# A change to a kernel

A Trainium2 kernel in raw Bass. Each change is traced through the code before it is run; then its result is given, and at the end why.

## The inputs

From the reference program:

~~~python
D_MODEL = 2048
BATCH = 1
SEQ = 256
DEPTH = 2
GRID_W = 64
CTX_LEN = 256
D_MLSTM = D_MODEL // 2
N_MLSTM_HEADS = 4
MLSTM_HEAD_DIM = D_MLSTM // N_MLSTM_HEADS
MLSTM_CHUNK = 64
QK_CONV = 3
N_DIR = 2
D_POOL = D_MODEL - D_MLSTM
POOL_WINDOWS = (2, 4, 8, 16)
N_POOL_GROUPS = len(POOL_WINDOWS)
POOL_GROUP_DIM = D_POOL // N_POOL_GROUPS
N_GATE = 2 * N_DIR * N_MLSTM_HEADS
N_IN_EVEN = 5 * D_MLSTM + N_GATE + 2 * D_POOL
EVEN_SPLITS = (D_MLSTM, 2 * D_MLSTM, 3 * D_MLSTM, 4 * D_MLSTM, 5 * D_MLSTM,
               5 * D_MLSTM + N_GATE, 5 * D_MLSTM + N_GATE + D_POOL)
D_SGU = D_MODEL
N_SGU_HEADS = 8
SGU_HEAD_DIM = D_SGU // N_SGU_HEADS
SGU_CHUNK = 128
N_IN_ODD = 3 * D_SGU
N_EVEN = (DEPTH + 1) // 2
N_ODD = DEPTH // 2
DEEPNORM_ALPHA = (2.0 * DEPTH) ** 0.25
DEEPNORM_BETA = (8.0 * DEPTH) ** -0.25
LN_EPS = 1e-5
DEPTH_2 = 1
N_MEM = 256
RET_HEADS = 8
RET_QK_DIM = 128
RET_V_DIM = 256
D_RET_QK = RET_HEADS * RET_QK_DIM
D_RET_V = RET_HEADS * RET_V_DIM
def setup_inputs(seed=0):
    out = dict(first_inputs(seed))
    for name, value in second_inputs(seed + 1).items():
        if name != "x":
            out[name + "_2"] = value
    return out
def setup_inputs(seed=0):
    import zlib
    import numpy as np
    out = dict(_drawn_inputs(seed))
    spreads = {}
    factors = {'ctx': 5.785,
     'c_ctx': 3.019,
     'ada_b': 4.972,
     'conv_qk': 4.685,
     'b_igate': 200.0,
     'b_fgate': 2.854,
     'mh_norm_g': 8.0,
     'pool_scale': 8.0,
     'sgu_ln_g': 8.0,
     'sgu_ln_b': 8.0,
     'b_sp': 7.042,
     'norm_mix_w_2': 7.474,
     'ret_gn_w_2': 8.0,
     'rnn_conv_b_2': 8.0,
     'rg_b_a_2': 38.954,
     'rg_b_x_2': 29.124,
     'norm_xa_w_2': 8.0,
     'norm_mem_w_2': 8.0,
     'norm_ffn_w_2': 19.94,
     'ffn_conv_b_2': 39.084,
     'final_norm_w_2': 20.14}
    for name, (base, spread) in spreads.items():
        noise = np.random.default_rng([zlib.crc32(name.encode()), seed]).standard_normal(out[name].shape)
        drawn = base * np.exp(spread * noise) if base else spread * noise
        out[name] = __import__('jax').numpy.asarray(drawn.astype(out[name].dtype))
    for name, factor in factors.items():
        out[name] = (out[name] * factor).astype(out[name].dtype)
    return out
~~~

## The kernel

This version passes the check below. Parts that the changes do not touch are left out, as marked.

~~~python
from contextlib import ExitStack
import numpy as np
import concourse.bass as bass
import concourse.mybir as mybir
F32 = mybir.dt.float32
F32R = mybir.dt.float32r
I32 = mybir.dt.int32
ALU = mybir.AluOpType
ACT = mybir.ActivationFunctionType
AX = mybir.AxisListType.X
P = 128
T = 256
D = 2048
DC = D // P
NCOL = 512
KU = 2
UNIT = KU * NCOL
RING = 4
MLSTM_H, MLSTM_D = 4, 256
POOL_G = 4
POOL_WINDOWS = (2, 4, 8, 16)
GRID_W = 64
SGU_H, SGU_CHUNK = 8, 128
RET_H, RET_QK, RET_V = 8, 128, 256
XA_H, XA_D = 4, 512
FF = 5632
# ... lines 27 to 32 stand in the diff
PI_BELOW = 3.1415925
PARAM_COLUMNS = [
# ... lines 35 to 41 stand in the diff
for _name, _n in PARAM_COLUMNS:
    COL[_name] = _at
# ... lines 44 to 74 stand in the diff
    Stage("mlstm_z", "w_mlstm_z", "F", 1, act=2, dve=1, ready=1),
    Stage("pool_z", "w_pool_z", "F", 1, act=2, dve=1, ready=1),
# ... lines 77 to 102 left out
    _s.ready = int(_s.ready)
# ... lines 104 to 107 left out
    ACT_DONE[_s.name], DVE_DONE[_s.name] = _a, _d
STAGE = {_s.name: _s for _s in STAGES}
# ... lines 110 to 116 stand in the diff
    ("ffn_norm", 1, 1, 0), ("ffn_pair", 0, 8, 8), ("final", 1, 1, 1),
]
BEFORE, AFTER = {}, {}
_c = dict(pe=0, act=0, dve=0)
for _name, *_n in SECTIONS:
    BEFORE[_name] = dict(_c)
    _c = {k: _c[k] + n for k, n in zip(("pe", "act", "dve"), _n)}
    AFTER[_name] = dict(_c)
PAIR = dict(mem=8, ctx=16, lat=24, even_out=28, sgu=36, odd_out=40, mix=48, ret_proj=52, rnn_proj=56, mix_out=60,
            xa=68, xa_o=72, ffn=80, ffn_down=91)
class Steps:
    def __init__(self, eng, own, sems):
        self.eng, self.own, self.sems, self.at, self.n = eng, own, sems, 0, 0
    def wait(self, **need):
        for k, n in need.items():
            self.eng.wait_ge(self.sems[k], BEFORE[SECTIONS[self.at][0]][k] + n)
    def done(self, instruction):
        instruction.then_inc(self.sems[self.own], 1)
        self.n += 1
    def end(self, name):
        assert SECTIONS[self.at][0] == name, (name, SECTIONS[self.at])
        before, after = BEFORE[name][self.own], AFTER[name][self.own]
# ... lines 139 to 142 left out
    def __init__(self):
        self.v, self.i, self.step = 0, None, 0
    def add(self, n=1):
# ... lines 146 to 150 left out
    before = [c.v for c, _ in counts]
# ... lines 152 to 161 left out
def build(nc, t):
    ctx = ExitStack()
    with ctx:
# ... lines 165 to 167 left out
        def sb(name, shape, dt=F32):
# ... lines 169 to 173 left out
        w_hi = sb("w_hi", [P, RING, KU, NCOL], F32R)
        w_lo = sb("w_lo", [P, RING, KU, NCOL], F32R)
        a_hi = sb("a_hi", [P, DC, T], F32R)
        a_lo = sb("a_lo", [P, DC, T], F32R)
# ... lines 178 to 180 left out
        def wk(name, shape, offset, dt=F32):
            assert offset + int(np.prod(shape[1:])) * 4 <= 88 * 1024, name
# ... lines 183 to 210 stand in the diff
        k_tok = wk("k_tok", [P, 2, 4 * MLSTM_D], h_tok_at)
        mask_at = h_tok_at + 8 * K
        mask = wk("mask", [P, 2, 2, T], mask_at)
        pool_mat = wk("pool_mat", [P, POOL_G, P], mask_at + 4 * K)
        pool_tok = wk("pool_tok", [P, 2, 1024], 32 * K)
        pool_feat = wk("pool_feat", [P, 8, T], 40 * K)
        pool_y = wk("pool_y", [P, 8, T], 32 * K)
        pool_w = wk("pool_w", [P, 8, T], state_at)
        sgu_tok = wk("sgu_tok", [P, 2, D], 32 * K)
        sgu_s = wk("sgu_s", [P, DC, T], 48 * K)
        w_sp = wk("w_sp", [P, SGU_H, P], 64 * K)
        b_sp = wk("b_sp", [P, SGU_H, P], 68 * K)
        row_sum = wk("row_sum", [P, SGU_H, P], 72 * K)
# ... lines 224 to 227 left out
        ang_i = wk("ang_i", [P, T], 87 * K, I32)
# ... lines 229 to 243 left out
        prm = sb("prm", [P, N_PARAM])
        ident = sb("ident", [P, P])
        ones = sb("ones", [P, P])
        pick = sb("pick", [4, 4, P])
        mod = sb("mod", [P, 96, 2])
# ... lines 249 to 262 left out
        msc = ctx.enter_context(nc.psum_tensor("msc", [P, 4, NCOL], F32))
        def flat(tile):
            return tile[:].rearrange("p a b -> p (a b)")
        def col(name, c):
            return prm[:, bass.ds(COL[name] + c, 1)]
        def acc_f(g):
            return acc[:, 2 * g:2 * g + 2, :].rearrange("p a b -> p (a b)")
        def sem(name):
            return ctx.enter_context(nc.semaphore(name))
        raw_landed = [sem(f"raw_landed{i}") for i in range(RING)]
        hi_done, lo_done, unit_used = sem("hi_done"), sem("lo_done"), sem("unit_used")
        acc_free, ada_free = sem("acc_free"), sem("ada_free")
# ... lines 275 to 287 stand in the diff
        @block.sync
        def _(sp):
            for q in range(4):
                nc.sync.dma_start(mem[:, 4 * q:4 * q + 4, :], t["mem"][:, 4 * q:4 * q + 4, :]).then_inc(mem_in[q], 16)
            nc.sync.dma_start(prm[:], t["params"]).then_inc(consts_in, 16)
            nc.sync.dma_start(ident[:], t["ident"]).then_inc(consts_in, 16)
            nc.sync.dma_start(ones[:], t["ones"]).then_inc(consts_in, 16)
# ... lines 295 to 308 stand in the diff
            for stage in STAGES:
# ... lines 310 to 320 stand in the diff
                if stage.name == "sgu_v":
                    sp.wait_ge(pe_step, AFTER["pool"]["pe"])
                    nc.sync.dma_start(w_sp[:], t["w_sp"]).then_inc(sgu_in, 16)
                    nc.sync.dma_start(b_sp[:], t["b_sp"]).then_inc(sgu_in, 16)
                if stage.name == "ret_k":
                    sp.wait_ge(dve_step, AFTER["angles"]["dve"])
                    nc.sync.dma_start(decay[:], t["decay"]).then_inc(ret_in, 16)
                if stage.name == "rnn_x":
                    sp.wait_ge(unit_used, used(STAGE["ret_proj"]))
                    nc.sync.dma_start(rg_w[:], t["rg_w"]).then_inc(rg_in, 16)
                if stage.name == "xa_q":
                    sp.wait_ge(pair_ready, PAIR["mix_out"])
                    sp.wait_ge(kv_stored[0], 16 * 5)
                    sp.wait_ge(kv_stored[1], 16 * 5)
                    nc.sync.dma_start(flat(xa_kf), t["mem_k"]).then_inc(xa_in, 16)
                    nc.sync.dma_start(flat(xa_vt), t["mem_v"]).then_inc(xa_in, 16)
                load(stage)
            sp.wait_ge(dve_step, AFTER["final"]["dve"])
            nc.sync.dma_start(t["out"], y_out[:]).then_inc(y_stored, 16)
            sp.wait_ge(y_stored, 16)
        @block.tensor
        def _(pe):
            steps = Steps(pe, "pe", step_sems)
            pe.sem_inc(unit_used, RING)
            pe.sem_inc(acc_free, 2)
            pe.sem_inc(ada_free, 3)
            def run(name, hi, lo, ready, batch=0, between=None):
                stage = STAGE[name]
# ... lines 349 to 368 stand in the diff
                            between()
                        if first:
                            pe.wait_ge(acc_free, i * 2 + (stage.g0 + g + 1))
                        if batch and g == 0 and KU * k % batch == 0:
                            pe.wait_ge(pair_ready, ready + KU * k // batch + 1)
                        pe.wait_ge(lo_done, i * stage.n + (u + 1 + RING))
                        for c in range(KU):
                            kc = KU * k + c
                            begin, end = first and c == 0, last and c == KU - 1
                            if stage.mode == "F":
                                for m in range(4):
# ... lines 380 to 382 left out
                                    pe.matmul(out, wh, hi[:, kc, :], start=(begin and m % 2 == 0), stop=False,
                                              skip_group_check=True)
                                    pe.matmul(out, wh, lo[:, kc, :], start=False, stop=False,
                                              skip_group_check=True)
                                    mm = pe.matmul(out, wl, hi[:, kc, :], start=False, stop=end,
                                                   skip_group_check=True)
# ... lines 389 to 396 left out
                        mm.then_inc(unit_used, 1)
# ... lines 398 to 415 left out
            steps.end("cond")
            steps.end("mem_pair")
# ... lines 418 to 444 stand in the diff
                        mm = pe.transpose(msc[:, 0, 8 * r + 4 * tt:8 * r + 4 * tt + 4],
# ... lines 446 to 490 stand in the diff
                d, h = divmod(r, 4)
                for j in range(2):
                    for kc in range(2):
                        pe.matmul(msc[:, 0, j * T:(j + 1) * T], kf[:, 2 * h + kc, j * P:(j + 1) * P],
                                  qf[:, 2 * h + kc, :], start=(j == 0 and kc == 0), stop=(kc == 1),
                                  skip_group_check=True)
# ... lines 497 to 641 left out
            for h in range(XA_H):
# ... lines 643 to 655 left out
                if h >= 1:
                    pe.wait_ge(pair_ready, PAIR["xa"] + h)
# ... lines 658 to 672 left out
        def walk(stage, i, split, epilogues, last=False):
# ... lines 674 to 681 stand in the diff
                for i in range(stage.iters):
                    yield i, i == stage.iters - 1
# ... lines 684 to 687 left out
        def _(act):
            steps = Steps(act, "act", step_sems)
            done, dve = Count(), Count()
            def split(stage, i, j):
                u = stage.u0 + j
                slot = u % RING
                act.wait_ge(raw_landed[slot], i * (stage.n // RING * 16) + 16 * (u // RING + 1))
                act.wait_ge(unit_used, i * stage.n + (u + 1))
                nc.scalar.copy(w_hi[:, slot], raw[:, slot]).then_inc(hi_done, 1)
# ... lines 697 to 715 stand in the diff
            both = flat(buf_a)
            def to_buffer(func, scale=1.0):
                def group(i, g):
                    nc.scalar.activation(both, acc_f(g), func, scale=scale).then_inc(acc_free, 1)
# ... lines 720 to 722 left out
            def to_slab(slab, func=ACT.Copy, scale=1.0):
                def group(i, g):
                    nc.scalar.activation(flat(slab)[:, bass.ds(i * (8 * T) + g * (4 * T), 4 * T)], acc_f(g), func,
                                         scale=scale).then_inc(acc_free, 1)
# ... lines 727 to 789 left out
            def store(dst, tokens):
                def group(i, g):
                    act.wait_ge(kv_stored[g], i * 16 + stored[g].v)
                    nc.scalar.copy(kv_stage[:, g, :], acc_f(g)).then_inc(acc_free, 1)
# ... lines 794 to 799 left out
                    nc.scalar.dma_start(out, src).then_inc(kv_stored[g], 16)
# ... lines 801 to 815 left out
            def values(i, g):
# ... lines 817 to 819 left out
                mm.then_inc(acc_free, 1)
# ... lines 821 to 850 stand in the diff
            steps.end("lat_gates")
            for r in range(8):
                d, h = divmod(r, 4)
                steps.wait(dve=3 * r + 1)
                for j in range(2):
                    mm = nc.scalar.activation(buf_b[:, j, :], buf_a[:, j, :], ACT.Exp,
                                              bias=columns[:, (4 + d) * 2 + j, h:h + 1])
# ... lines 858 to 1023 left out
        def _(dve):
# ... lines 1025 to 1027 left out
            def split(stage, i, j):
                u = stage.u0 + j
                slot = u % RING
                dve.wait_ge(hi_done, i * stage.n + (u + 1))
                vec.tensor_tensor(w_lo[:, slot], raw[:, slot], w_hi[:, slot].bitcast(F32),
                                  ALU.subtract).then_inc(lo_done, 1)
# ... lines 1034 to 1039 stand in the diff
                    group(i, g)
# ... lines 1041 to 1047 stand in the diff
                def group(i, g):
                    act_at.add(n)
# ... lines 1050 to 1056 left out
            def pair(hi, lo, make, name, before=None):
                def low(q):
                    steps.wait(act=q + 1)
                    vec.tensor_tensor(lo[:, 2 * q:2 * q + 2, :], buf_a[:, 2 * (q % 2):2 * (q % 2) + 2, :],
                                      hi[:, 2 * q:2 * q + 2, :].bitcast(F32), ALU.subtract).then_inc(pair_ready, 1)
# ... lines 1062 to 1081 left out
            def log1p(out, e, t1, t2):
                vec.tensor_scalar(t1, e, 2.0, None, ALU.add)
                dve.drain()
                vec.reciprocal(t1, t1)
                dve.drain()
                vec.tensor_tensor(t1, t1, e, ALU.mult)
                dve.drain()
                vec.tensor_tensor(t2, t1, t1, ALU.mult)
                dve.drain()
                vec.tensor_scalar(out, t2, 1.0 / 17, None, ALU.mult)
                for n in (15, 13, 11, 9, 7, 5, 3):
                    dve.drain()
                    vec.scalar_tensor_tensor(out, out, 1.0 / n, t2, ALU.add, ALU.mult)
                dve.drain()
                vec.scalar_tensor_tensor(out, out, 1.0, t1, ALU.add, ALU.mult)
                dve.drain()
                vec.tensor_scalar(out, out, 2.0, None, ALU.mult)
                dve.drain()
            dve.sem_inc(lo_done, RING)
# ... lines 1101 to 1131 left out
            vec.tensor_scalar(lam[:, 1, :], prm[:, COL["rg_b_a"]:COL["rg_b_a"] + 16], 0.5, None, ALU.mult)
            vec.tensor_scalar(lam[:, 2, :], prm[:, COL["rg_b_x"]:COL["rg_b_x"] + 16], 0.5, None, ALU.mult)
# ... lines 1134 to 1152 stand in the diff
            dve.wait_ge(unit_used, used(STAGE["mem_v"]))
            pair(a_hi, a_lo, modulate(ctx_x, 0, 1), "ctx_pair")
# ... lines 1155 to 1161 left out
                        vec.tensor_scalar(dst[:, m, :], src[:, m, :], col(name, c + 2 * n + m), col("ffn_conv_b", c + m),
                                          ALU.mult, ALU.add)
# ... lines 1164 to 1170 left out
            def conv_qk(first):
                def group(i, g):
                    wait_act()
                    ran(conv3(buf_b, buf_a, ("conv_qk", 16), first + 4 * g, True))
# ... lines 1175 to 1196 stand in the diff
                                       ALU.add, ALU.bypass)
                dve.drain()
# ... lines 1199 to 1205 stand in the diff
                dve.drain()
                vec.tensor_scalar(small[:, 0:2], small[:, 0:2], 0.0, None, ALU.max)
                dve.drain()
                for d in range(2):
                    end = T - 1 if d == 0 else 0
                    vec.tensor_tensor(small[:, 2 + d:3 + d], rows[:, 2 + d, end:end + 1], small[:, d:d + 1], ALU.add)
# ... lines 1212 to 1218 stand in the diff
            dve.wait_ge(act_done, ACT_DONE["ctx_v"])
            for r in range(8):
# ... lines 1221 to 1237 stand in the diff
                vec.tensor_tensor_scan(rows[:, 15, ::-1], rows[:, 5, ::-1], rows[:, 5, ::-1], small[:, 3:4], ALU.max, ALU.bypass)
                vec.tensor_copy(rows[:, 12:14, :], rows[:, 4:6, :])
                dve.drain()
                for d in range(2):
                    vec.tensor_scalar(rows[:, 6 + d, :], rows[:, 14 + d, :], small[:, 2 + d:3 + d], -1.0, ALU.subtract, ALU.mult)
                steps.done(vec.scalar_tensor_tensor(rows[:, 0:2, :], rows[:, 2:4, :], -1.0, rows[:, 14:16, :], ALU.mult,
# ... lines 1244 to 1250 stand in the diff
            num = flat(buf_a)
            for r in range(8):
# ... lines 1253 to 1424 left out
            vec.tensor_scalar(ang, pos, col("inv_freq", 0), None, ALU.mult)
# ... lines 1426 to 1564 left out
            def gate_and_value(i, g):
# ... lines 1566 to 1585 left out
                vec.tensor_tensor(flat(h_lo)[:, bass.ds(i * (4 * T), 4 * T)], flat(buf_c),
                                  flat(h_hi)[:, bass.ds(i * (4 * T), 4 * T)].bitcast(F32),
                                  ALU.subtract).then_inc(pair_ready, 1)
# ... lines 1589 to 1592 left out
                mm = vec.scalar_tensor_tensor(y_out[:, c, :], x[:, c, :], col("final_norm", c), rstd[:], ALU.mult, ALU.mult)
            steps.done(mm)
            steps.end("final")
def units(w):
    k, n = w.shape
    w = w.reshape(k // (KU * P), KU, P, n // NCOL, NCOL).transpose(3, 0, 2, 1, 4)
    return np.ascontiguousarray(w).reshape(-1, P, UNIT)
def chunks(a):
# ... lines 1601 to 1606 stand in the diff
    mask = np.where(seen, 0.0, -1e30).astype(np.float32)
    mask = mask.reshape(2, 2, P, T).transpose(2, 0, 1, 3)
    pool = np.zeros((P, POOL_G, P))
    for g, w in enumerate(POOL_WINDOWS):
        for row in range(P // GRID_W):
            for pos in range(GRID_W):
                lo, hi = max(pos - w // 2, 0), min(pos + (w - 1 - w // 2), GRID_W - 1)
# ... lines 1614 to 1623 left out
    return {
        "ident": np.eye(P, dtype=np.float32), "ones": np.ones((P, P), np.float32), "pick": pick,
        "mask": np.ascontiguousarray(mask), "pool_mat": pool.astype(np.float32), "decay": decay.astype(np.float32),
        "inv_freq": np.tile(freq.astype(np.float32), 2),
        "rot_sign": np.repeat(np.float32([-1.0, 1.0]), half),
# ... lines 1629 to 1636 stand in the diff
        "sgu_ln_b": i["sgu_ln_b"], "norm_mix": i["norm_mix_w_2"], "ret_gn": i["ret_gn_w_2"],
        "rnn_conv_w": i["rnn_conv_w_2"], "rnn_conv_b": i["rnn_conv_b_2"], "rg_b_a": i["rg_b_a_2"],
# ... lines 1639 to 1646 left out
    assert out["params"].shape == (P, N_PARAM)
# ... lines 1648 to 1663 stand in the diff
    out["w_even_out"] = units(i["w_out_even"][0])
# ... lines 1665 to 1670 left out
    first = 0
# ... lines 1672 to 1692 left out
    t["mem_k"] = nc.dram_tensor("mem_k", (P, DC * T), F32).ap()
    t["mem_v"] = nc.dram_tensor("mem_v", (P, 2 * D), F32).ap()
# ... lines 1695 to 1698 left out
~~~

## The check

Each version is built for the chip and then run in the instruction-level simulator with its race detector on. The run must end, and the outputs must be finite and agree with the reference within bounds. A version can fail by a data race, a semaphore race, a deadlock, NaN or inf, wrong values, a read of memory that it has not written, or a refusal by the build. The simulator fills memory that was never written with NaN and refuses most reads of bytes that still belong to an earlier tile.

## Change 1, to the kernel above

~~~diff
--- before.py
+++ after.py
@@ -27,6 +27,7 @@
 FC = FF // P
 ALPHA = float((2.0 * 2) ** 0.25)
 LN_EPS, GN_EPS, RMS_EPS = 1e-5, 1e-5, 1e-6
+GATE_UNITS = DC * P // UNIT
 VA = MLSTM_D + 1
 ROUND = 1.5 * 2 ** 23
 TWO_PI_PARTS = [6.28125, 0.0019350051879882812, 3.0199159795074593e-07]
@@ -35,7 +36,7 @@
     ("ada_b", 96), ("post_ln_g", 32), ("post_ln_b", 32), ("conv_qk", 48), ("mh_norm_g", 8), ("pool_scale", 8),
     ("sgu_ln_g", 16), ("sgu_ln_b", 16), ("norm_mix", 16), ("ret_gn", 16), ("rnn_conv_w", 64), ("rnn_conv_b", 16),
     ("rg_b_a", 16), ("rg_b_x", 16), ("rg_lambda", 16), ("norm_xa", 16), ("norm_mem", 16), ("norm_ffn", 16),
-    ("ffn_conv_w", 3 * 2 * FC), ("ffn_conv_b", 2 * FC), ("final_norm", 16), ("gate_bias", 16), ("inv_freq", 1), ("rot_sign", 1),
+    ("ffn_conv_w", 3 * 2 * FC), ("ffn_conv_b", 2 * FC), ("final_norm", 16), ("gate_bias", 1), ("inv_freq", 1), ("rot_sign", 1),
 ]
 COL = {}
 _at = 0
@@ -44,31 +45,30 @@
     _at += _n
 N_PARAM = _at
 class Stage:
-    def __init__(self, name, weights, mode, iters, group_units=DC // KU, first=0, ada=None, act=1, dve=0, ready=0):
-        self.name, self.weights, self.mode, self.iters, self.first = name, weights, mode, iters, first
-        self.group_units, self.ada = group_units, ada
+    def __init__(self, name, weights, mode, iters, group_units=DC // KU, ada=None, gate=False, act=1, dve=0, ready=0):
+        self.name, self.weights, self.mode, self.iters = name, weights, mode, iters
+        self.group_units, self.ada, self.gate = group_units, ada, gate
         self.act, self.dve, self.ready = act * 2, dve * 2, ready * 2
-        if ada is None:
-            self.kinds = [("w", g, k) for g in range(2) for k in range(group_units)]
-        else:
-            self.kinds = []
-            w = a = 0
-            for u in range(4 * 2 * group_units):
-                if u % 4 == 0:
-                    self.kinds.append(("w", w // group_units, w % group_units))
-                    w += 1
-                else:
-                    self.kinds.append(("a", a // group_units, a % group_units))
-                    a += 1
+        self.n_w = 2 * group_units
+        self.kinds = [("w", *divmod(n, group_units), (n + 1) % group_units == 0) for n in range(self.n_w)]
+        if ada is not None:
+            mixed = []
+            for n in range(self.n_w // 2):
+                a = [("a", *divmod(3 * n + m, DC // KU), (3 * n + m + 1) % (DC // KU) == 0) for m in range(3)]
+                mixed += [self.kinds[2 * n], a[0], self.kinds[2 * n + 1], a[1], a[2]]
+            self.kinds = mixed
+        if gate:
+            self.kinds += [("x", 0, k, k == GATE_UNITS - 1) for k in range(GATE_UNITS)]
         self.n = len(self.kinds)
         self.total = self.n * iters
+        assert iters == 1 or self.n % RING == 0
 STAGES = [
-    Stage("mem_k", "w_mem", "F", 2, ada=0, act=1),
-    Stage("mem_v", "w_mem", "T", 2, ada=12, act=1, first=128),
-    Stage("ctx_k", "w_k", "F", 1, act=2, dve=1),
-    Stage("ctx_v", "w_v", "T", 1, act=1),
-    Stage("lat_k", "w_k", "F", 1, act=2, dve=1),
-    Stage("lat_v", "w_v", "T", 1, act=1),
+    Stage("mem_k", "w_xa_k", "F", 2, ada=0),
+    Stage("mem_v", "w_xa_v", "T", 2, ada=6),
+    Stage("ctx_k", "w_k", "F", 1, ada=12, gate=True, act=2, dve=1),
+    Stage("ctx_v", "w_v", "T", 1, ada=15),
+    Stage("lat_k", "w_k", "F", 1, ada=18, gate=True, act=2, dve=1),
+    Stage("lat_v", "w_v", "T", 1, ada=21),
     Stage("lat_q", "w_q", "F", 1, act=2, dve=1),
     Stage("lat_o", "w_o", "T", 1, act=1, dve=1),
     Stage("pool_u", "w_pool_u", "T", 1, act=1),
@@ -110,7 +110,7 @@
 LAST = STAGES[-1]
 SECTIONS = [
     ("mem_norm", 1, 5, 4), ("cond", 0, 2, 2), ("mem_pair", 0, 8, 8), ("lam", 0, 1, 1), ("mod", 1, 0, 1),
-    ("ctx_pair", 0, 8, 8), ("ctx_gates", 13, 13, 12), ("lat_pair", 0, 8, 8), ("lat_gates", 3, 2, 4),
+    ("ctx_pair", 0, 8, 8), ("ctx_gates", 11, 12, 10), ("lat_pair", 0, 8, 8), ("lat_gates", 1, 2, 3),
     ("mlstm", 16, 8, 24), ("mh_norm", 2, 3, 2), ("pool", 4, 4, 0), ("ln0", 1, 1, 1), ("sgu_pair", 0, 8, 8),
     ("sgu_mix", 5, 2, 6), ("ln1", 1, 1, 1), ("mix_norm", 1, 5, 8), ("mix_pair", 0, 8, 8), ("angles", 0, 1, 2), ("retention", 20, 13, 10),
     ("rglru", 16, 36, 16), ("xa_norm", 1, 1, 0), ("xa_pair", 0, 8, 8), ("attention", 12, 12, 8),
@@ -183,28 +183,25 @@
             return place(name, shape, dt, work + offset)
         K = 1024
         mem = wk("mem", [P, DC, T], 0)
-        mod_rows = wk("mod_rows", [4, 96 * P], 16 * K)
-        cond_pair = wk("cond_pair", [P, DC, P], 64 * K, F32R)
+        mod_rows = wk("mod_rows", [4, 48 * P], 16 * K)
+        cond_pair = wk("cond_pair", [P, DC, P], 80 * K, F32R)
         kv_stage = wk("kv_stage", [P, 2, 2 * NCOL], 72 * K)
-        cond = wk("cond", [P, DC, 2], 80 * K)
-        cond_silu = wk("cond_silu", [P, DC, 2], 80 * K + 128)
+        cond = wk("cond", [P, DC, 2], 30 * K)
+        cond_silu = wk("cond_silu", [P, DC, 2], 30 * K + 128)
         square = wk("square", [P, DC, T], 32 * K)
         ctx_x = wk("ctx_x", [P, DC, T], 0)
         rows = wk("rows", [4, 16, T], 0)
-        gate_w = wk("gate_w", [P, DC, 16], 16 * K)
-        gate_hi = wk("gate_hi", [P, DC, 16], 17 * K, F32R)
-        gate_lo = wk("gate_lo", [P, DC, 16], 18 * K, F32R)
-        gates = wk("gates", [P, 2, 16], 19 * K)
-        columns = wk("columns", [P, 16, 4], 19 * K + 128)
-        small = wk("small", [4, 4], 19 * K + 512)
-        gate_tmp = wk("gate_tmp", [P, 4, 2, 8], 20 * K)
+        mod_rows2 = wk("mod_rows2", [4, 2, 3 * NCOL], 18 * K)
+        gate_tmp = wk("gate_tmp", [P, 5, T], 40 * K - 128)
+        columns = wk("columns", [P, 16, 4], 16 * K)
+        small = wk("small", [4, 4], 17 * K)
         b_hi = wk("b_hi", [P, DC, T], 0, F32R)
         b_lo = wk("b_lo", [P, DC, T], 16 * K, F32R)
-        kf = wk("kf", [P, 8, T], 32 * K)
-        qf = wk("qf", [P, 8, T], 40 * K)
-        va = wk("va", [P, 2, MLSTM_H, VA], 48 * K)
-        h_feat = wk("h_feat", [P, 8, T], 48 * K)
-        state_at = 48 * K + 2 * MLSTM_H * VA * 4
+        kf = wk("kf", [P, 8, T], 32 * K - 128)
+        qf = wk("qf", [P, 8, T], 40 * K - 128)
+        va = wk("va", [P, 2, MLSTM_H, VA], 48 * K - 128)
+        h_feat = wk("h_feat", [P, 8, T], 48 * K - 128)
+        state_at = 48 * K - 128 + 2 * MLSTM_H * VA * 4
         state = wk("state", [P, 8, 2, VA], state_at)
         h_tok_at = state_at + 16 * VA * 4
         h_tok = wk("h_tok", [P, 2, 4 * MLSTM_D], h_tok_at)
@@ -275,13 +272,14 @@
         act_done, dve_done, pair_ready = sem("act_done"), sem("dve_done"), sem("pair_ready")
         consts_in, x_in, cond_in = sem("consts_in"), sem("x_in"), sem("cond_in")
         mem_in = [sem(f"mem_in{q}") for q in range(4)]
-        ctx_in, gate_in, pool_in, sgu_in = sem("ctx_in"), sem("gate_in"), sem("pool_in"), sem("sgu_in")
+        ctx_in, pool_in, sgu_in = sem("ctx_in"), sem("pool_in"), sem("sgu_in")
         ret_in, rg_in, xa_in, mask_in = sem("ret_in"), sem("rg_in"), sem("xa_in"), sem("mask_in")
         kv_stored = [sem("kv_stored0"), sem("kv_stored1")]
         y_stored = sem("y_stored")
         pe_step, act_step, dve_step = sem("pe_step"), sem("act_step"), sem("dve_step")
         step_sems = dict(pe=pe_step, act=act_step, dve=dve_step)
         eps_set = sem("eps_set")
+        rows_turned = sem("rows_turned")
         block = ctx.enter_context(nc.Block())
         def used(stage):
             return RING + stage.u0 + stage.total
@@ -295,14 +293,17 @@
             nc.sync.dma_start(pick[:], t["pick"]).then_inc(consts_in, 16)
             nc.sync.dma_start(cond[:], t["cond"]).then_inc(cond_in, 16)
             nc.sync.dma_start(x[:], t["x"]).then_inc(x_in, 16)
-            nc.sync.dma_start(ang_i[:], t["positions"].partition_broadcast(P)).then_inc(ret_in, 16)
             def load(stage):
-                src = t[stage.weights]
                 for i in rounds(sp, stage.iters):
-                    for j in range(stage.n):
+                    for j, (kind, g, k, _) in enumerate(stage.kinds):
                         u = stage.u0 + j
                         sp.wait_ge(lo_done, i * stage.n + (u + 1))
-                        at_ = i * stage.n + (stage.first + j)
+                        if kind == "w":
+                            src, at_ = t[stage.weights], i * stage.n_w + (g * stage.group_units + k)
+                        elif kind == "a":
+                            src, at_ = t["w_ada"], i * (3 * DC // KU) + ((stage.ada + g) * (DC // KU) + k)
+                        else:
+                            src, at_ = t["w_gate"], k
                         nc.sync.dma_start(raw[:, u % RING].rearrange("p a b -> p (a b)"),
                                           src[bass.ds(at_, 1), :, :].rearrange("a p n -> p (a n)")
                                           ).then_inc(raw_landed[u % RING], 16)
@@ -310,11 +311,11 @@
                 if stage.name == "mem_v":
                     sp.wait_ge(pair_ready, PAIR["mem"])
                     nc.sync.dma_start(ctx_x[:], t["ctx"]).then_inc(ctx_in, 16)
-                if stage.name == "ctx_v":
-                    sp.wait_ge(pair_ready, PAIR["ctx"])
-                    nc.sync.dma_start(gate_w[:], t["gate_w"]).then_inc(gate_in, 16)
+                if stage.name == "lat_o":
+                    sp.wait_ge(unit_used, used(STAGE["lat_v"]))
                     nc.sync.dma_start(mask[:], t["mask"]).then_inc(mask_in, 16)
                     nc.sync.dma_start(pool_mat[:], t["pool_mat"]).then_inc(mask_in, 16)
+                    nc.sync.dma_start(ang_i[:], t["positions"].partition_broadcast(P)).then_inc(ret_in, 16)
                 if stage.name == "pool_u":
                     sp.wait_ge(pe_step, AFTER["mlstm"]["pe"])
                     nc.sync.dma_start(pool_w[:], t["pool_w"]).then_inc(pool_in, 16)
@@ -349,20 +350,34 @@
                 for i in rounds(pe, stage.iters):
                     if not batch:
                         pe.wait_ge(pair_ready, ready)
-                    for j, (kind, g, k) in enumerate(stage.kinds):
+                    for j, (kind, g, k, ends) in enumerate(stage.kinds):
                         u = stage.u0 + j
                         slot = u % RING
-                        first, last = k == 0, k == stage.group_units - 1
+                        first, last = k == 0, ends
                         if kind == "a":
                             if first:
-                                pe.wait_ge(ada_free, i * 6 + (stage.ada + g + 1))
+                                pe.wait_ge(ada_free, i * 3 + (stage.ada + g + 1))
                             pe.wait_ge(lo_done, i * stage.n + (u + 1 + RING))
                             for c in range(KU):
                                 kc = KU * k + c
-                                pe.matmul(msc[:, g % 3, :], cond_pair[:, kc, :], w_hi[:, slot, c, :],
+                                pe.matmul(msc[:, g, :], cond_pair[:, kc, :], w_hi[:, slot, c, :],
                                           start=(first and c == 0), stop=False)
-                                mm = pe.matmul(msc[:, g % 3, :], cond_pair[:, kc, :], w_lo[:, slot, c, :],
+                                mm = pe.matmul(msc[:, g, :], cond_pair[:, kc, :], w_lo[:, slot, c, :],
                                                start=False, stop=(last and c == KU - 1))
+                            mm.then_inc(unit_used, 1)
+                            continue
+                        if kind == "x":
+                            if first:
+                                pe.wait_ge(ada_free, stage.ada + 3 + 3)
+                            pe.wait_ge(lo_done, u + 1 + RING)
+                            w_h = w_hi[:, slot].rearrange("p a b -> p (a b)")
+                            w_l = w_lo[:, slot].rearrange("p a b -> p (a b)")
+                            for c in range(UNIT // P):
+                                kc = UNIT // P * k + c
+                                cols = slice(c * P, (c + 1) * P)
+                                pe.matmul(msc[:, 2, 0:T], w_h[:, cols], hi[:, kc, :], start=(kc == 0), stop=False)
+                                pe.matmul(msc[:, 2, 0:T], w_h[:, cols], lo[:, kc, :], start=False, stop=False)
+                                mm = pe.matmul(msc[:, 2, 0:T], w_l[:, cols], hi[:, kc, :], start=False, stop=(kc == DC - 1))
                             mm.then_inc(unit_used, 1)
                             continue
                         if first and g == 1 and between:
@@ -418,27 +433,18 @@
             steps.end("lam")
             run("mem_k", a_hi, a_lo, 0, batch=2)
             run("mem_v", a_hi, a_lo, PAIR["mem"])
-            pe.wait_ge(ada_free, 3 + 24)
-            for c in range(96):
+            pe.wait_ge(ada_free, 3 + 12)
+            for c in range(48):
                 mm = pe.transpose(msc[:, 3, 4 * c:4 * c + 4], mod_rows[:, c * P:(c + 1) * P], ident[0:4, 0:4])
             steps.done(mm)
             steps.end("mod")
             steps.end("ctx_pair")
-            def gate_logits():
-                for tt in range(2):
-                    for kc in range(DC):
-                        for n, (a, w) in enumerate(((a_hi, gate_hi), (a_lo, gate_hi), (a_hi, gate_lo))):
-                            mm = pe.matmul(msc[:, 0, 16 * tt:16 * tt + 16], a[:, kc, tt * P:(tt + 1) * P],
-                                           w[:, kc, :], start=(kc == 0 and n == 0 and tt == 0),
-                                           stop=(kc == DC - 1 and n == 2), skip_group_check=True)
-                steps.done(mm)
-            def gate_rows():
-                for kind in range(4):
-                    for tt in range(2):
-                        at_ = (kind % 2) * T + tt * P
-                        mm = pe.transpose(msc[0:4, 1 + kind // 2, at_:at_ + P],
-                                          gates[:, tt, 4 * kind:4 * kind + 4], ident[:])
-                steps.done(mm)
+            def turn_rows(n):
+                pe.wait_ge(ada_free, 3 + 12 + 3 * (n + 1))
+                for c in range(12):
+                    at_ = 4 * (48 + 12 * n + c)
+                    mm = pe.transpose(msc[:, 3, at_:at_ + 4], mod_rows2[:, n % 2, c * P:(c + 1) * P], ident[0:4, 0:4])
+                mm.then_inc(rows_turned, 1)
             def row_columns(first, n):
                 for r in range(n):
                     for tt in range(2):
@@ -446,45 +452,44 @@
                                           rows[:, first + r, tt * P:(tt + 1) * P], ident[0:4, 0:4])
                 steps.done(mm)
             run("ctx_k", a_hi, a_lo, PAIR["mem"], batch=2)
-            steps.wait(dve=1)
-            gate_logits()
-            def ctx_gate_rows():
-                steps.wait(dve=3)
-                gate_rows()
-            run("ctx_v", a_hi, a_lo, PAIR["ctx"], between=ctx_gate_rows)
+            def in_ctx_v():
+                steps.wait(dve=1)
+                turn_rows(0)
+            run("ctx_v", a_hi, a_lo, PAIR["ctx"], between=in_ctx_v)
             pe.wait_ge(act_done, ACT_DONE["ctx_v"])
             for tt in range(2):
                 for c in range(8):
                     mm = pe.transpose(acc[:, 2 * tt + c // 4, (c % 4) * P:(c % 4 + 1) * P],
                                       kf[:, c, tt * P:(tt + 1) * P], ident[:])
                 steps.done(mm)
-            steps.wait(act=5)
+            turn_rows(1)
+            steps.wait(act=4)
             row_columns(8, 2)
             for r in range(8):
                 h = r % 4
                 buf = flat(buf_b) if r % 2 == 0 else flat(buf_c)
-                steps.wait(dve=5 + r)
+                steps.wait(dve=3 + r)
                 if r >= 2:
-                    steps.wait(act=6 + r - 2)
+                    steps.wait(act=5 + r - 2)
                 for kc in range(2):
                     for tt in range(2):
                         mm = pe.matmul(acc[:, 2 * (r % 2) + kc, 0:VA],
                                        k_tok[:, tt, h * MLSTM_D + kc * P:h * MLSTM_D + (kc + 1) * P],
                                        buf[:, tt * VA:(tt + 1) * VA], start=(tt == 0), stop=(tt == 1))
                 steps.done(mm)
-            steps.wait(act=13)
+            steps.wait(act=12)
             steps.end("ctx_gates")
             steps.end("lat_pair")
             run("lat_k", a_hi, a_lo, PAIR["ctx"], batch=2)
-            gate_logits()
-            def lat_gate_rows():
-                steps.wait(dve=2)
-                gate_rows()
-            run("lat_v", a_hi, a_lo, PAIR["lat"], between=lat_gate_rows)
+            def in_lat_v():
+                steps.wait(dve=1)
+                turn_rows(2)
+            run("lat_v", a_hi, a_lo, PAIR["lat"], between=in_lat_v)
             run("lat_q", a_hi, a_lo, PAIR["lat"])
-            steps.wait(act=2, dve=3)
+            turn_rows(3)
+            steps.wait(act=2, dve=2)
             row_columns(8, 6)
-            steps.wait(dve=4)
+            steps.wait(dve=3)
             steps.end("lat_gates")
             pe.wait_ge(act_done, ACT_DONE["lat_q"])
             for r in range(8):
@@ -674,8 +679,8 @@
             for j in range(stage.n):
                 if not (last and j + RING >= stage.n):
                     split(stage, i, j + RING)
-                kind, g, k = stage.kinds[j]
-                if k == stage.group_units - 1:
+                kind, g, _, ends = stage.kinds[j]
+                if ends:
                     epilogues[kind](i, g, i * stage.n + (stage.u0 + j + 1 + RING))
         def stage_rounds(eng, stage, *counts):
             if stage is LAST:
@@ -697,19 +702,27 @@
             def ran(instruction):
                 instruction.then_inc(act_done, 1)
                 done.add()
+            def forget_exp(i, g, n_used):
+                steps.wait(dve=1)
+                steps.done(nc.scalar.activation(gate_tmp[64:P, 2, :], gate_tmp[64:P, 1, :], ACT.Exp, scale=-1.0))
             def run(name, group):
                 stage = STAGE[name]
                 def rows_out(i, g, n_used):
+                    if stage.ada >= 18 and g == 0:
+                        act.wait_ge(rows_turned, stage.ada // 3 - 5)
                     act.wait_ge(unit_used, n_used)
-                    at_ = i * (6 * NCOL) + (stage.ada + g) * NCOL
-                    nc.scalar.copy(mod_rows[:, bass.ds(at_, NCOL)], msc[0:4, g % 3, :]).then_inc(ada_free, 1)
+                    if stage.ada < 12:
+                        out = mod_rows[:, bass.ds(i * (3 * NCOL) + (stage.ada + g) * NCOL, NCOL)]
+                    else:
+                        out = mod_rows2[:, stage.ada // 3 % 2, g * NCOL:(g + 1) * NCOL]
+                    nc.scalar.copy(out, msc[0:4, g, :]).then_inc(ada_free, 1)
                 def finish(i, g, n_used):
                     act.wait_ge(unit_used, n_used)
                     if dve.v:
                         act.wait_ge(dve_done, dve.at())
                     group(i, g)
                 for i, last in stage_rounds(act, stage, (done, stage.act), (dve, stage.dve)):
-                    walk(stage, i, split, {"w": finish, "a": rows_out}, last)
+                    walk(stage, i, split, {"w": finish, "a": rows_out, "x": forget_exp}, last)
             def out_and_free(out, g, func=ACT.Copy, scale=1.0, width=None):
                 src = acc_f(g) if width is None else acc[:, 2 * g:2 * g + 2, :]
                 return nc.scalar.activation(out, src, func, scale=scale)
@@ -821,30 +834,23 @@
                 act.drain()
                 ran(act.nop())
             run("ctx_k", conv_silu(kf))
-            act.wait_ge(gate_in, 16)
-            steps.done(nc.scalar.copy(gate_hi[:], gate_w[:]))
-            def forget_exp(n):
-                steps.wait(dve=n)
-                steps.done(nc.scalar.activation(gate_tmp[:, 1], gate_tmp[:, 0], ACT.Exp, scale=-1.0))
-            forget_exp(2)
             run("ctx_v", values)
             act.wait_ge(kv_stored[0], 16 * 5)
             act.wait_ge(kv_stored[1], 16 * 5)
             for tt in range(2):
-                steps.wait(pe=3 + tt)
+                steps.wait(pe=1 + tt)
                 steps.done(nc.scalar.copy(k_tok[:, tt, :], acc_f(tt)))
-            steps.wait(dve=4)
+            steps.wait(dve=2)
             steps.done(nc.scalar.activation(rows[:, 8:10, :], rows[:, 6:8, :], ACT.Exp))
             for r in range(8):
-                steps.wait(pe=6 + r)
+                steps.wait(pe=4 + r)
                 steps.done(nc.scalar.activation(state[:, r, :, :], acc[:, 2 * (r % 2):2 * (r % 2) + 2, 0:VA], ACT.Copy,
                                                 scale=MLSTM_D ** -0.5))
             steps.end("ctx_gates")
             pair(a_hi, "lat_pair")
             run("lat_k", conv_silu(kf))
-            forget_exp(1)
             run("lat_v", values)
-            steps.wait(dve=3)
+            steps.wait(dve=2)
             nc.scalar.activation(rows[:, 8:10, :], rows[:, 6:8, :], ACT.Exp)
             steps.done(nc.scalar.activation(rows[:, 10:12, :], rows[:, 0:2, :], ACT.Exp))
             run("lat_q", conv_silu(qf))
@@ -1034,6 +1040,16 @@
             def ran(instruction):
                 instruction.then_inc(dve_done, 1)
                 done.add()
+            def gates_out(i, g, n_used):
+                dve.wait_ge(unit_used, n_used)
+                vec.tensor_scalar(gate_tmp[:, 0, :], msc[:, 2, 0:T], col("gate_bias", 0), None, ALU.add)
+                dve.drain()
+                z = gate_tmp[64:P, 0, :]
+                steps.done(vec.scalar_tensor_tensor(gate_tmp[64:P, 1, :], z, -1.0, z, ALU.mult, ALU.max))
+                steps.wait(act=1)
+                log1p(gate_tmp[64:P, 3, :], gate_tmp[64:P, 2, :], gate_tmp[64:P, 1, :], gate_tmp[64:P, 4, :])
+                vec.scalar_tensor_tensor(z, z, 0.0, gate_tmp[64:P, 3, :], ALU.min, ALU.subtract)
+                dve.drain()
             def run(name, group, between=None):
                 stage = STAGE[name]
                 def finish(i, g, n_used):
@@ -1041,7 +1057,7 @@
                     if g == 0 and between:
                         between()
                 for i, last in stage_rounds(dve, stage, (done, stage.dve), (act_at, stage.act)):
-                    walk(stage, i, split, {"w": finish, "a": lambda i, g, n: None}, last)
+                    walk(stage, i, split, {"w": finish, "a": lambda i, g, n: None, "x": gates_out}, last)
             def wait_act(n=1):
                 dve.wait_ge(act_done, act_at.add(n))
             def none(n=1):
@@ -1134,19 +1150,21 @@
             steps.end("lam")
             run("mem_k", none())
             run("mem_v", none())
+            def make_mod(layer):
+                part = mod[:, 48 * layer:48 * layer + 48, :]
+                rows4 = msc[:, 3, 192 * layer:192 * layer + 192].rearrange("p (c n) -> p c n", n=4)
+                vec.tensor_copy(part, rows4[:, :, 0:4:2])
+                dve.drain()
+                vec.tensor_tensor(part, part, rows4[:, :, 1:4:2], ALU.add)
+                dve.drain()
+                bias = prm[:, COL["ada_b"] + 48 * layer:COL["ada_b"] + 48 * layer + 48]
+                vec.tensor_tensor(part, part, bias.unsqueeze(2).to_broadcast([P, 48, 2]), ALU.add)
+                dve.drain()
+                scale = mod[:, 48 * layer + 16:48 * layer + 32, :]
+                vec.tensor_scalar(scale, scale, 1.0, None, ALU.add)
+                dve.drain()
             steps.wait(pe=1)
-            rows4 = msc[:, 3, 0:384].rearrange("p (c n) -> p c n", n=4)
-            vec.tensor_copy(mod[:], rows4[:, :, 0:4:2])
-            dve.drain()
-            vec.tensor_tensor(mod[:], mod[:], rows4[:, :, 1:4:2], ALU.add)
-            dve.drain()
-            vec.tensor_tensor(mod[:], mod[:], prm[:, COL["ada_b"]:COL["ada_b"] + 96].unsqueeze(2).to_broadcast([P, 96, 2]),
-                              ALU.add)
-            dve.drain()
-            for layer in range(2):
-                scale = mod[:, 48 * layer + 16:48 * layer + 32, :]
-                mm = vec.tensor_scalar(scale, scale, 1.0, None, ALU.add)
-            dve.drain()
+            make_mod(0)
             steps.done(dve.drain())
             steps.end("mod")
             dve.wait_ge(ctx_in, 16)
@@ -1175,22 +1193,10 @@
                     act_at.add()
                 return group
             run("ctx_k", conv_qk(8))
-            steps.wait(act=1)
-            steps.done(vec.tensor_tensor(gate_lo[:], gate_w[:], gate_hi[:].bitcast(F32), ALU.subtract))
-            def gates_out(n_act):
-                steps.wait(pe=1)
-                bias = prm[:, COL["gate_bias"]:COL["gate_bias"] + 16].unsqueeze(1).to_broadcast([P, 2, 16])
-                vec.tensor_tensor(gates[:], msc[:, 0, 0:32].rearrange("p (a b) -> p a b", a=2), bias, ALU.add)
-                dve.drain()
-                z = gates[:, :, 8:16]
-                steps.done(vec.scalar_tensor_tensor(gate_tmp[:, 0], z, -1.0, z, ALU.mult, ALU.max))
-                steps.wait(act=n_act)
-                log1p(gate_tmp[:, 2], gate_tmp[:, 1], gate_tmp[:, 0], gate_tmp[:, 3])
-                steps.done(vec.scalar_tensor_tensor(z, z, 0.0, gate_tmp[:, 2], ALU.min, ALU.subtract))
             def decays():
-                steps.wait(pe=2)
-                vec.tensor_copy(rows[:, 0:2, :].rearrange("p a b -> p (a b)"), msc[0:4, 1, :])
-                vec.tensor_copy(log_f, msc[0:4, 2, :])
+                for d in range(2):
+                    vec.tensor_copy(rows[:, d, :], gate_tmp[32 * d:32 * d + 4, 0, :])
+                    vec.tensor_copy(rows[:, 12 + d, :], gate_tmp[64 + 32 * d:68 + 32 * d, 0, :])
                 dve.drain()
                 vec.tensor_tensor_scan(rows[:, 2, :], log_f[:, 0:T], log_f[:, 0:T], 0.0, ALU.add, ALU.bypass)
                 vec.tensor_tensor_scan(rows[:, 3, ::-1], log_f[:, T:2 * T][:, ::-1], log_f[:, T:2 * T][:, ::-1], 0.0,
@@ -1199,7 +1205,6 @@
                 vec.tensor_tensor(rows[:, 4:6, :], rows[:, 0:2, :], rows[:, 2:4, :], ALU.subtract)
                 dve.drain()
             log_f = rows[:, 12:14, :].rearrange("p a b -> p (a b)")
-            gates_out(2)
             def ctx_rows():
                 decays()
                 vec.tensor_reduce(small[:, 0:2], rows[:, 4:6, :], AX, ALU.max)
@@ -1212,7 +1217,7 @@
                     mm = vec.tensor_scalar(rows[:, 6 + d, :], rows[:, 4 + d, :], small[:, d:d + 1], None, ALU.subtract)
                 steps.done(mm)
             run("ctx_v", none(), between=ctx_rows)
-            steps.wait(pe=5)
+            steps.wait(pe=3)
             vec.tensor_copy(columns[:, 0:4, :].rearrange("p a b -> p (a b)"), msc[:, 0, 0:16])
             vec.memset(va[:, :, :, MLSTM_D:VA], 1.0)
             dve.drain()
@@ -1221,17 +1226,16 @@
                 d, h = divmod(r, 4)
                 buf = flat(buf_b) if r % 2 == 0 else flat(buf_c)
                 if r >= 2:
-                    steps.wait(pe=6 + r - 2)
+                    steps.wait(pe=4 + r - 2)
                 for tt in range(2):
                     mm = vec.tensor_scalar(buf[:, tt * VA:(tt + 1) * VA], va[:, tt, h, :], columns[:, 2 * d + tt, h:h + 1],
                                            None, ALU.mult)
                 steps.done(mm)
             steps.end("ctx_gates")
             dve.wait_ge(x_in, 16)
-            dve.wait_ge(pe_step, BEFORE["ctx_gates"]["pe"] + 1)
+            dve.wait_ge(unit_used, used(STAGE["ctx_v"]))
             pair(a_hi, a_lo, modulate(x, 0, 0), "lat_pair")
             run("lat_k", conv_qk(8))
-            gates_out(1)
             def lat_rows():
                 decays()
                 vec.tensor_tensor_scan(rows[:, 14, :], rows[:, 4, :], rows[:, 4, :], small[:, 2:3], ALU.max, ALU.bypass)
@@ -1244,7 +1248,9 @@
                                                     ALU.subtract))
             run("lat_v", none(), between=lat_rows)
             run("lat_q", conv_qk(0))
-            steps.wait(pe=3)
+            dve.wait_ge(rows_turned, 4)
+            make_mod(1)
+            steps.wait(pe=1)
             steps.done(vec.tensor_copy(columns[:, 0:12, :].rearrange("p a b -> p (a b)"), msc[:, 0, 0:48]))
             steps.end("lat_gates")
             dve.wait_ge(mask_in, 32)
@@ -1601,6 +1607,10 @@
     return np.ascontiguousarray(a.reshape(a.shape[0], -1, P).transpose(2, 1, 0))
 def columns_of(v):
     return v.reshape(-1, P).T
+def spread_heads(a):
+    out = np.zeros((a.shape[0], 4, 32), a.dtype)
+    out[:, :, :4] = a.reshape(a.shape[0], 4, 4)
+    return out.reshape(a.shape[0], P)
 def constants():
     s, q = np.arange(T)[:, None], np.arange(T)[None, :]
     seen = np.stack([s <= q, s >= q])
@@ -1629,8 +1639,7 @@
     }
 def lay_out(i):
     const = constants()
-    bias = np.concatenate([i["b_igate"][0].reshape(1, -1), i["b_fgate"][0].reshape(1, -1)], axis=1)
-    bias = np.broadcast_to(bias, (P, 16))
+    bias = spread_heads(np.concatenate([i["b_igate"][0].reshape(1, -1), i["b_fgate"][0].reshape(1, -1)], axis=1)).T
     parts = {
         "ada_b": i["ada_b"], "post_ln_g": i["post_ln_g"], "post_ln_b": i["post_ln_b"], "conv_qk": i["conv_qk"],
         "mh_norm_g": i["mh_norm_g"], "pool_scale": i["pool_scale"], "sgu_ln_g": i["sgu_ln_g"],
@@ -1648,16 +1657,14 @@
     out["x"], out["ctx"], out["mem"] = chunks(i["x"][0]), chunks(i["ctx"][0]), chunks(i["mem_2"][0])
     out["cond"] = np.ascontiguousarray(np.stack([i["c"][0].reshape(DC, P).T, i["c_ctx"].reshape(DC, P).T], axis=2))
     out["positions"] = np.ascontiguousarray(i["positions_2"].reshape(T))
-    kv = np.concatenate([units(i["xa_w_k_2"][0]), units(i["xa_w_v_2"][0])])
-    ada = np.concatenate([units(i["ada_w"][0]), units(i["ada_w"][1])])
-    n = len(kv)
-    out["w_mem"] = np.concatenate([kv[:, None], ada.reshape(n, 3, P, UNIT)], axis=1).reshape(4 * n, P, UNIT)
+    out["w_xa_k"], out["w_xa_v"] = units(i["xa_w_k_2"][0]), units(i["xa_w_v_2"][0])
+    out["w_ada"] = np.concatenate([units(i["ada_w"][0]), units(i["ada_w"][1])])
     w = i["w_in_even"][0]
     n_m = MLSTM_H * MLSTM_D
     for k, name in enumerate(("w_q", "w_k", "w_v", "w_o", "w_mlstm_z")):
         out[name] = units(w[:, k * n_m:(k + 1) * n_m])
-    gate = w[:, 5 * n_m:5 * n_m + 16]
-    out["gate_w"] = np.ascontiguousarray(gate.reshape(DC, P, 16).transpose(1, 0, 2))
+    gate = spread_heads(w[:, 5 * n_m:5 * n_m + 16])
+    out["w_gate"] = np.ascontiguousarray(gate.reshape(GATE_UNITS, UNIT // P, P, P).transpose(0, 2, 1, 3)).reshape(-1, P, UNIT)
     out["w_pool_u"] = units(w[:, 5 * n_m + 16:6 * n_m + 16])
     out["w_pool_z"] = units(w[:, 6 * n_m + 16:])
     out["pool_w"] = np.ascontiguousarray(i["pool_w"][0].reshape(POOL_G, 2, P, 256).transpose(2, 0, 1, 3)).reshape(P, 8, 256)
~~~

### Trace

1. Hunks in order.
- `GATE_UNITS` = 16*128/1024 = 2; `gate_bias` becomes one column.
- `Stage`: kinds become 4-tuples. Ada units ("a") are spread over six stages, gate units ("x") end ctx_k and lat_k.
- `SECTIONS`: ctx_gates 11/12/10, lat_gates 1/2/3.
- Work area: mod_rows halved, cond_pair to 80K, new mod_rows2, gate_tmp resized and moved; kf, qf, va, h_feat and the state/h_tok/mask chain go down 128 bytes.
- Semaphores: gate_in gone, rows_turned new.
- SP: source chosen by kind; mask, pool_mat and ang_i load before lat_o.
- PE: banks 0..2 of msc for ada, bank 2 for gates, bank 3 for `turn_rows`.
- ACT: forget_exp, rows_out. DVE: gates_out, make_mod, decays.
- Host layout: w_xa_k, w_xa_v, w_ada, w_gate, spread bias.

2. Unit lists. group_units = 8, so n_w = 16. Eight trips of the mixed loop give `[w, a, w, a, a]`, 40 units with 24 "a" = 3 groups of 8. 40 % 4 = 0 satisfies the assert for mem_k and mem_v (iters 2). ctx_k and lat_k have 42 units and iters 1. The w_ada index `i * 24 + (ada + g) * 8 + k` runs groups 0..5 in mem_k, 6..11 in mem_v, 12..14, 15..17, 18..20, 21..23 after that. 24 groups of 512 columns make 12288 = 96*128. Closed.

3. Does any ada group overwrite an unread bank? Group G waits `ada_free >= G + 1`; three initial increments plus G-2 evacuations give that value, so G-3 in the same bank is out. "x" waits `ada + 6`: all three groups of its stage are out. Bank 2 is next written by ctx_v group 2, whose first unit is "a" number 16. `in_ctx_v` stands before w number 8, after only 12 "a" units, and waits dve=1, which DVE signals after `msc[:, 2, 0:T]` was read and drained. The same holds in lat_v. Closed by `steps.wait(dve=1)`.

4. Gate numbers. Unit k covers kc = 8k..8k+7; the host's `(2, 8, P, P).transpose(0, 2, 1, 3)` gives [unit, p, c, column], matching the slices. Output is [128, 256] in one bank, started only at kc=0. Kinds land at partitions 0, 32, 64, 96, four heads each. `decays` copies 0:4 and 32:36 to rows 0, 1 and 64:68, 96:100 to rows 12, 13. Padding gives z=0, finite. `a_hi` is replaced only after DVE waits `used(STAGE["ctx_v"])`. Closed.

5. Step counts. ctx_gates PE: 2 k_tok + 1 columns + 8 = 11. ACT: 1 + 2 + 1 + 8 = 12. DVE: 1 + 1 + 8 = 10. Waits: the PE matmul for r is step 4+r; ACT waits 4+r, DVE waits 4+r-2; the ACT state copy is 5+r, PE waits 5+r-2; DVE's scaled tile is 3+r. lat_gates: PE 1, ACT 2, DVE 3, all matching. Closed.

6. Is there a cycle in the gate handoff? DVE gates_out signals dve=1, ACT forget_exp waits it and signals act=1, DVE goes on. Both sit after the same j=41 split; PE needs `lo_done` for its gate units and, before the first of them, `ada_free`. SP's new wait for used(lat_v) stands before lat_o's loads, while lat_q was already loaded. No cycle.

7. mod_rows2. ctx_k writes half 0, ctx_v half 1; lat_k half 0 after rows_turned >= 1, lat_v half 1 after >= 2. turn_rows(n) waits 18, 21, 24, 27, each equal to 15 plus 3 per finished stage. make_mod(1) waits 4. Bank 3 columns 192..383 are separate from layer 0, and make_mod(0) ended before the ctx pairs that PE waited on. Closed.

8. Work-area bytes.
- kf 32640..40832; gate_tmp 40832..45952; qf 40832..49024; va 49024..57248.
- state 57248..73696; k_tok/h_tok 73696..81888; mask 81888..85984; pool_mat 85984..88032.
- kv_stage 73728..81920; cond_pair 81920..90112, exactly 88K; ang_i 89088..90112.

k_tok ends before cond_pair, which must live to lat_v. mask and ang_i overlap cond_pair but load after used(lat_v). qf over gate_tmp: ACT writes qf after DVE's lat_q conv, which follows the drained decays. cond at 30K lies inside mod_rows (16384..40960), written only after PE has consumed cond_pair. mod_rows2 18432..30720 misses columns at 16384 and small at 17408. These close.

9. Which unmoved tiles neighbour the moved ones? `pool_feat = wk("pool_feat", [P, 8, T], 40 * K)` stays at 40960..49152. `h_feat` is now 49024..57216, where it was 49152..57344. Formerly the two only touched; now 128 bytes are common: pool_feat[:, 7, 224:256] and h_feat[:, 0, 0:32], on all 128 partitions. pool_tok and pool_y (32768..40960) miss h_feat, and pool_w at 57248 clears its end at 57216.

10. Are both live at once? mh_norm precedes pool in `SECTIONS`, so by its name h_feat holds the normalised mLSTM output when pool begins. The stages run pool_u, mlstm_z, pool_z; a z gate on h_feat belongs to mlstm_z. If the pool section stands right after pool_u, its evacuation into pool_feat replaces h_feat[:, 0, 0:32] before mlstm_z reads it: 32 tokens of 128 channels become pool features, finite and wrong. If it stands after mlstm_z, the overlap is harmless. The lines that place it are left out. The old layout kept h_feat clear of pool_tok, pool_feat, pool_y and pool_w alike, which fits simultaneous life.

11. Could the overlap show as a race instead? That needs an access to `h_feat` and one to `pool_feat`, at least one of them a write, without a wait or an explicit drain between them; those lines are also left out. A final read through mlstm_z would come after the replacement and give wrong numbers in either case.

12. Weighing. Counts, banks, semaphores and the gate path close. The one open place is the 128-byte overlap made by lowering h_feat while pool_feat stays. The byte overlap is certain; simultaneous life is likely from the section and stage order. Corrupted mLSTM features feed w_even_out and all later layers, so wrong values are the leading forecast, a race is second, and a pass remains possible if mlstm_z consumes h_feat first.

Verdict before the run: it gives wrong values (chance of passing: 45 in 100).

### Result

The version read memory that it had not written, or went out of bounds.

~~~text
RuntimeError: Attempt to read data for sbuf tensor h_feat_73 (id: 30) accessed memory that's potentially conflicting with
  - pool_feat_80 (line 167, 
~~~

## Trying a fix

Steps 9 and 10 found it: the read of `h_feat_73` meets `pool_feat_80` on the shared bytes 49024..49152; the message is cut after "line 167,". `h_feat` must start at 48K again, and `pool_w` must then leave `state_at` for 56K, clear of its end.

~~~diff
--- before.py
+++ after.py
@@ -201,5 +201,5 @@
         qf = wk("qf", [P, 8, T], 40 * K - 128)
         va = wk("va", [P, 2, MLSTM_H, VA], 48 * K - 128)
-        h_feat = wk("h_feat", [P, 8, T], 48 * K - 128)
+        h_feat = wk("h_feat", [P, 8, T], 48 * K)
         state_at = 48 * K - 128 + 2 * MLSTM_H * VA * 4
         state = wk("state", [P, 8, 2, VA], state_at)
@@ -213,5 +213,5 @@
         pool_feat = wk("pool_feat", [P, 8, T], 40 * K)
         pool_y = wk("pool_y", [P, 8, T], 32 * K)
-        pool_w = wk("pool_w", [P, 8, T], state_at)
+        pool_w = wk("pool_w", [P, 8, T], 56 * K)
         sgu_tok = wk("sgu_tok", [P, 2, D], 32 * K)
         sgu_s = wk("sgu_s", [P, DC, T], 48 * K)
~~~

`pool_feat` ends at 49152, `h_feat` takes 49152..57344 and `pool_w` 57344..65536, so the three only touch, and `w_sp` begins at 65536. The new cost is 96 bytes of `h_feat` over the start of `state`; both `state` and the already overlapped `va` are likely last read in the mlstm section, before `h_feat` is written. A later fault in left-out lines that the first one hid is the main remaining risk. Chance of passing: 85 in 100.

The patched version passed the check.

The run confirms that both moves together clear the check, though not on a chip. They cure the fault and keep the rest of the change, giving up the 128-byte shift of `h_feat`. "`h_feat` must start at 48K again" is too strong: moving `pool_feat` and its neighbours could also part the two. The forecast guessed from left-out lines when `state` and `va` are last read. The `pool_w` move was not tested alone.

## Why change 1 failed

The rule that decides the case is the check's: most reads of bytes that still belong to an earlier tile are refused, this read of `h_feat` among them. It stops the run before any comparison of values.

Before the change, abutment protected these lines: `pool_feat` ended where `h_feat` began, and `pool_w` began at 57376, past the end of `h_feat` at 57344.

A chip would likely be harmed too, by the code's addresses: the last 32 tokens of `pool_feat[:, 7]` and the first 32 of `h_feat[:, 0]` are the same storage, so if the pool section fills `pool_feat` before `h_feat` is read, `h_feat` is read with pool features in it. Not run on a chip.

The trace in hindsight. Step 9 found the exact pair and the 128 bytes, and step 10 the likely order of events. Step 12 then went wrong: "wrong values are the leading forecast". Step 11 had likewise claimed that a late read would "give wrong numbers in either case". Neither tested the read against the check's own sentence, that the simulator "refuses most reads of bytes that still belong to an earlier tile". `h_feat` and `pool_feat` are separate `wk` tensors over the same bytes, so a read through one name after a write through the other is refused before any number is compared.

The verdict also left near-even odds of a pass, although step 10 had noted that the old layout kept `h_feat` clear of all four pool tiles. The deciding numbers of steps 9 and 10 hold, and the patched version leaves the counts and waits of steps 3, 5 and 7 as they were.

To carry over. When a change shifts some fixed-offset tiles of a shared work area, recompute the start and the end of each moved tile against every tile left in place. If one tile is read after the other has been written over their shared bytes, forecast this checker's refusal of the read, which most such reads meet, rather than wrong values.
